# A change to a kernel

A Trainium2 kernel in Tile. Each change is traced through the code before it is run; then its result is given, and at the end why.

## The inputs

From the reference program:

~~~python
D_MODEL = 1024
BATCH = 1
SEQ = 256
DEPTH = 2
N_META = 16
CHUNK = 128
PAD = CHUNK - N_META
EPS = 1e-6
NEG_INF = -1e30
D_FF = 2816
FOX_HEADS = 8
FOX_DIM = 64
FOX_W = FOX_HEADS * FOX_DIM
GDN_HEADS = 4
GDN_DK = 128
GDN_DV = 128
GDN_CONV = 4
GDN_QKW = GDN_HEADS * GDN_DK
GDN_VW = GDN_HEADS * GDN_DV
GDN_QKV = 2 * GDN_QKW + GDN_VW
HYB_SIZES = (FOX_W, FOX_W, FOX_W, FOX_HEADS, GDN_QKV, GDN_HEADS, GDN_HEADS, GDN_VW)
HYB_IN = 3 * FOX_W + FOX_HEADS + GDN_QKV + 2 * GDN_HEADS + GDN_VW
MIX_W = FOX_W + GDN_VW
RWKV_HEAD = 64
RWKV_HEADS = D_MODEL // RWKV_HEAD
RWKV_DECAY_LORA = 64
RWKV_A_LORA = 64
RWKV_GATE_LORA = 160
RWKV_GN_EPS = 64e-5
_first_inputs = first_inputs
_narrow_inputs = first_inputs
ATTN_HEADS = 8
HEAD_DIM = 64
ATTN_W = ATTN_HEADS * 2 * HEAD_DIM
Q_BLOCK = 128
LRU_W = D_MODEL
LRU_BLOCKS = 8
LRU_BW = LRU_W // LRU_BLOCKS
LRU_C = 8.0
CONV_W = 4
N_BRANCH = 2
IN_COLS = 3 * ATTN_W + 2 * LRU_W + N_BRANCH * D_MODEL
PEER_HEADS = 8
N_KEYS = 128
def setup_inputs(seed=0):
    out = dict(first_inputs(seed))
    for name, value in second_inputs(seed + 1).items():
        if name != "x":
            out[name + "_2"] = value
    return out
def setup_inputs(seed=0):
    import zlib
    import numpy as np
    out = dict(_drawn_inputs(seed))
    spreads = {}
    factors = {'lambda_qk_2': 3.553,
     'subln_g_2': 29.877,
     'conv_b_2': 6.587,
     'gate_a_b_2': 23.674,
     'gate_x_b_2': 22.879}
    for name, (base, spread) in spreads.items():
        noise = np.random.default_rng([zlib.crc32(name.encode()), seed]).standard_normal(out[name].shape)
        drawn = base * np.exp(spread * noise) if base else spread * noise
        out[name] = __import__('jax').numpy.asarray(drawn.astype(out[name].dtype))
    for name, factor in factors.items():
        out[name] = (out[name] * factor).astype(out[name].dtype)
    return out
~~~

## The kernel

This version passes the check below. Parts that the changes do not touch are left out, as marked.

~~~python
import math
from contextlib import ExitStack, contextmanager
import numpy as np
import concourse.bass as bass
import concourse.tile as tile
from concourse import mybir
F32 = mybir.dt.float32
F32R = mybir.dt.float32r
BF16 = mybir.dt.bfloat16
U32 = mybir.dt.uint32
I32 = mybir.dt.int32
U8 = mybir.dt.uint8
AF = mybir.ActivationFunctionType
OP = mybir.AluOpType
AX = mybir.AxisListType
PSUM = bass.MemoryType.PSUM
P = 128
KT = 8
T1 = 272
NM = 16
# ... lines 21 to 23 left out
        self.tiles = tiles
# ... lines 25 to 28 left out
class Core:
    def __init__(self, tc, ctx, a):
        self.tc, self.nc, self.ctx, self.a = tc, tc.nc, ctx, a
        nc = self.nc
        self.cp = ctx.enter_context(tc.tile_pool(name="cp", bufs=1))
        self.wp = ctx.enter_context(tc.tile_pool(name="wp", bufs=2))
        self.xp = ctx.enter_context(tc.tile_pool(name="xp", bufs=2))
        self.tp = ctx.enter_context(tc.tile_pool(name="tp", bufs=3))
# ... lines 37 to 40 left out
        self.mhalf = self.cp.tile([P, 4], F32, name="mhalf")
        nc.gpsimd.memset(self.mhalf, -0.5)
        self.ident = self.cp.tile([P, P], F32, name="ident")
        nc.sync.dma_start(self.ident, a["consts"][:, COFF["id"][0] : COFF["id"][0] + P])
    def nm(self, s):
        self.n += 1
        return f"{s}_{self.n}"
    def pmm(self, shape=(P, 512), tag="mm", bufs=3):
        return self.ps.tile(list(shape), F32, name=self.nm(tag), tag=tag, bufs=bufs)
# ... lines 50 to 83 left out
    def split(self, src, T, tag, bufs=2):
# ... lines 85 to 90 left out
    def rstd(self, h, T, n, eps):
        nc = self.nc
        acc = self.tp.tile([P, T], F32, name=self.nm("sq"), tag="sqa", bufs=1)
        nc.scalar.activation(acc, h[0], AF.Square)
        for k in range(1, len(h)):
            sq = self.tp.tile([P, T], F32, name=self.nm("sq"), tag="sq", bufs=2)
# ... lines 97 to 99 left out
        tiles = TILES if T == T1 else tuple((t, P) for t in range(0, T, P))
# ... lines 101 to 105 left out
        r = self.tp.tile([P, T], F32, name=self.nm("rs"), tag="sqa", bufs=1)
# ... lines 107 to 116 left out
            d = self.tp.tile([P, P], F32, name=self.nm("dg"), tag="dg", bufs=2)
# ... lines 118 to 120 left out
    def rsqrt(self, r, m, t):
        V = self.nc.vector
        i = r.bitcast(I32)
        V.tensor_scalar(i, m.bitcast(I32), 1, None, op0=OP.logical_shift_right)
        V.tensor_scalar(i, i, -1, 0x5F3759DF, op0=OP.mult, op1=OP.add)
        for _ in range(3):
            V.scalar_tensor_tensor(t, m, -0.5, r, op0=OP.mult, op1=OP.mult)
            V.tensor_tensor(t, t, r, op=OP.mult)
            V.scalar_tensor_tensor(r, t, 1.5, r, op0=OP.add, op1=OP.mult)
    def prep(self, h, g, T, eps=1e-6):
# ... lines 131 to 144 left out
    def ffn(self, h, g, w_in, w_out, T, lo=0):
# ... lines 146 to 182 left out
def wblocks(w):
    K, M = w.shape
# ... lines 185 to 188 left out
    T, D = x.shape
# ... lines 190 to 197 left out
def const_array():
# ... lines 199 to 215 left out
    e2 = np.zeros((P, 8, 16))
# ... lines 217 to 237 left out
class Block1(Core):
# ... lines 239 to 262 left out
        nc.scalar.activation(e, e, AF.Exp, scale=-1.0)
# ... lines 264 to 275 left out
        nc, a, T = self.nc, self.a, T1
        with ExitStack() as ctx:
            self._hybrid(ctx, h, g)
    def _hybrid(self, ctx, h, g):
        nc, a, T = self.nc, self.a, T1
        hp = ctx.enter_context(self.tc.tile_pool(name=self.nm("hy"), bufs=1))
        V, S, G, M, TR = nc.vector, nc.scalar, nc.gpsimd, nc.tensor.matmul, nc.tensor.transpose
        nm, after, tick = self.nm, self.after, self.tick
        def ht(shape, name, dt=F32, tag=None, bufs=1):
            return hp.tile(list(shape), dt, name=nm(name), tag=tag or name, bufs=bufs)
        psm = lambda: self.pmm(tag="sm", bufs=4)
        ident, ones = self.ident, self.ones
# ... lines 288 to 300 left out
        V.tensor_scalar(r8, r, 0.125, None, op0=OP.mult)
        cw = self.cols_in(hp, a["hyb_conv"], 48)
        og = self.cols_in(hp, a["hyb_o_gain"], 1)
        V.tensor_scalar(og, og, 0.5, None, op0=OP.mult)
        bias = ht([P, 16], "bias")
        G.dma_start(bias, a["hyb_bias"].partition_broadcast(P))
        def bcast(p, rh, rl, j, n):
            M(p, selr[:n, j * P : j * P + P], rh, start=True, stop=False)
            M(p, selr[:n, j * P : j * P + P], rl, start=False, stop=True)
# ... lines 310 to 319 left out
        row, rowh, rowl = ht([12, T], "row"), ht([12, T], "rowh", F32R), ht([12, T], "rowl", F32R)
# ... lines 321 to 392 left out
        def conv(j):
# ... lines 394 to 406 left out
            if j < 8:
                sq = ht([P, T], "csq", bufs=2)
# ... lines 409 to 416 left out
        def factors():
            nt, rt = ht([P, 3, 8], "nt"), ht([P, 3, 8], "rt")
# ... lines 419 to 447 left out
        lt, at, Ns = ([ht([P, 4, n], f"{t}{i}") for i, (_, n) in enumerate(TILES)] for t in ("LT", "at", "nn"))
# ... lines 449 to 482 left out
        def fv(j, o):
            p = psm()
            for i, (t0, n) in enumerate(TILES[1:]):
                TR(p[:, i * P : (i + 1) * P], o[:, t0 : t0 + n], ident)
            TR(p[:16, 2 * P : 3 * P], o[:, :16], ident)
# ... lines 488 to 491 left out
        def gate(hd):
            p = proj(12 + hd)
            z = ht([P, T], "cy", bufs=2)
            V.tensor_tensor(z, p, r, op=OP.mult)
            th = ht([P, T], "cth", bufs=2)
            S.activation(th, z, AF.Tanh, scale=0.5)
            V.scalar_tensor_tensor(gz[:, hd], th, 1.0, z, op0=OP.add, op1=OP.mult)
# ... lines 499 to 504 left out
        for j in range(4):
            gate(j)
# ... lines 507 to 515 left out
        def recur():
            st = None
            for i, (t0, n) in enumerate(TILES):
                R = vb[i]
                if st is not None:
                    p = psm()
                    for hd in range(4):
                        M(p[:n, hd * P : (hd + 1) * P], kn[:, hd, t0 : t0 + n], st[:, hd], start=True, stop=True)
# ... lines 524 to 531 left out
                if i < 2:
                    u2 = ht([P, 4, P], "u2")
                    V.tensor_tensor(u2[:n], p[:n].rearrange("p (a b) -> p a b", a=4), el[:n, i].unsqueeze(2).to_broadcast([n, 4, P]), op=OP.mult)
                yield
                if i < 2:
# ... lines 537 to 539 left out
                    s2 = ht([P, 4, P], "st", bufs=2)
                    if st is None:
                        V.tensor_copy(s2.rearrange("p a b -> p (a b)"), ps)
                    else:
                        for hd in range(4):
                            V.scalar_tensor_tensor(s2[:, hd], st[:, hd], dl[:, i, hd : hd + 1], ps[:, hd * P : (hd + 1) * P], op0=OP.mult, op1=OP.add)
                p = psm()
                for hd in range(4):
                    if st is not None:
                        M(p[:, hd * n : (hd + 1) * n], st[:, hd], qd[:, hd, t0 : t0 + n], start=True, stop=False)
                    M(p[:, hd * n : (hd + 1) * n], u[:n, hd], at[i][:n, hd], start=st is None, stop=True)
                S.copy(o_g[:, :, t0 : t0 + n], p[:, : 4 * n].rearrange("p (a b) -> p a b", a=4))
                if i < 2:
                    st = s2
                attn.append(finish(i))
                yield
        def finish(i):
            t0, n = TILES[i]
            sl = slice(t0, t0 + n)
            sq = ht([P, 4, n], f"ivx{i}")
            S.activation(sq, o_g[:, :, sl], AF.Square)
            p = psm()
            for hd in range(4):
                M(p[:n, hd : hd + 1], sq[:, hd], ones[:, :1], start=True, stop=True)
            ns, rs = ht([P, 4], "ns"), ht([P, 4], "rs")
            V.tensor_scalar(ns[:n], p[:n, :4], 1.0 / P, 1e-6, op0=OP.mult, op1=OP.add)
            self.rsqrt(rs[:n], ns[:n], ht([P, 4], "rqt")[:n])
            yield
            d = ht([P, 4, n], f"ivt{i}")
            for hd in range(4):
                V.tensor_scalar(d[:n, hd], ident[:n, :n], rs[:n, hd : hd + 1], None, op0=OP.mult)
            p = psm()
            for hd in range(4):
                M(p[:, hd * n : (hd + 1) * n], ones[:n], d[:n, hd], start=True, stop=True)
            x = o_g[:, :, sl]
            V.tensor_tensor(x, x, p[:, : 4 * n].rearrange("p (a b) -> p a b", a=4), op=OP.mult)
            V.scalar_tensor_tensor(x, x, og, gz[:, :, sl], op0=OP.mult, op1=OP.mult)
            S.copy(oh[1][:, :, sl], x)
            V.tensor_tensor(ol[1][:, :, sl], x, oh[1][:, :, sl], op=OP.subtract)
            yield
        def attend(j, i):
# ... lines 581 to 584 left out
            ps = [self.pmm()[:n, :nk] for q in range(2)]
            for q, p in enumerate(ps):
                hd, b = 2 * j + q, slice(64 * q, 64 * q + 64)
# ... lines 588 to 594 left out
            V.tensor_tensor(mc[:n], mx[:n], c, op=OP.subtract)
            V.scalar_tensor_tensor(mc[:n], mc[:n], -1.0, c, op0=OP.mult, op1=OP.subtract)
            for q, p in enumerate(ps):
                S.activation(L[:n, q, :nk], p, AF.Exp, bias=mc[:n, q : q + 1], accum_out=sm[:n, q : q + 1])
# ... lines 599 to 605 left out
            for i2 in range(1, i + 1):
                for q in range(2):
                    c = (2 * (i2 - 1) + q) * P
                    TR(p[:, c : c + n], L[:n, q, TILES[i2][0] : TILES[i2][0] + P], ident[:n, :n])
# ... lines 610 to 612 left out
            for q in range(2):
                TR(p[:16, q * n : (q + 1) * n], L[:n, q, :16], ident[:n, :n])
# ... lines 615 to 617 left out
            for q in range(2):
                b = slice(64 * q, 64 * q + 64)
# ... lines 620 to 623 left out
            V.tensor_tensor(ol[0][:, j, t0:nk], p[:, :n], oh[0][:, j, t0:nk], op=OP.subtract)
# ... lines 625 to 639 left out
        while attn:
            for t in list(attn):
                if next(t, self) is self:
                    attn.remove(t)
        for m in range(KT):
            wh, wl = self.wload(a["hyb_w_out"][m], KT * P)
            p = self.pmm()
# ... lines 647 to 650 left out
    def cols_in(self, pool, src, n):
        t = pool.tile([P, n], F32, name=self.nm("col"))
        self.nc.sync.dma_start(t, src)
        return t
    def inverse(self, LT, N, Tt, X, mask, n, H, levels, psm):
        nc = self.nc
        V, S, M = nc.vector, nc.scalar, nc.tensor.matmul
        ident = self.ident[:n, :n]
        v3 = lambda p: p[:n, : H * n].rearrange("p (a b) -> p a b", a=H)
        mk = lambda b, t=0: mask[:n, (7 * t + b) * P : (7 * t + b) * P + n].unsqueeze(1).to_broadcast([n, H, n])
        def flip(dst, src):
            p = psm()
            for q in range(H):
                nc.tensor.transpose(p[:n, q * n : (q + 1) * n], src[:, q], ident)
            S.copy(dst, v3(p))
        S.copy(N, ident.unsqueeze(1).to_broadcast([n, H, n]))
# ... lines 667 to 687 left out
    def round(self, tasks):
        return [t for t in tasks if next(t, self) is not self]
    def together(self, tasks, width, until=None, aside=None, once=False):
        active = self.active
        while tasks or active:
            while tasks and len(active) < width:
                active.append(tasks.pop(0))
            for t in list(active):
                if next(t, self) is self:
                    active.remove(t)
            if aside is not None and next(aside, self) is self:
                aside = None
            if once or until is not None and until not in active and until not in tasks:
                break
        for _ in aside or ():
            pass
    def weave(self, *parts):
        parts = [[g, n, 0] for g, n in zip(parts[::2], parts[1::2])]
        while parts:
            t = min(parts, key=lambda t: (t[2] + 0.5) / t[1])
            t[2] += 1
            if next(t[0], self) is self:
# ... lines 710 to 713 left out
    def _rwkv(self, ctx, h, g):
        nc, a, T = self.nc, self.a, T1
        V, S, G, M, TR = nc.vector, nc.scalar, nc.gpsimd, nc.tensor.matmul, nc.tensor.transpose
        nm = self.nm
        psm = lambda: self.pmm(tag="sm", bufs=4)
        op_ = ctx.enter_context(self.tc.tile_pool(name=nm("ro"), bufs=1))
# ... lines 720 to 724 left out
        NT = 256
        C05 = math.exp(-0.5)
        ident = self.ident
        e2 = self.konst(op_, "e2")
# ... lines 729 to 734 left out
        col = lambda q, m: vec[:, q * KT + m : q * KT + m + 1]
        A0, KK, KA, RK, LW, LB, MU = range(7)
# ... lines 737 to 739 left out
        AR = [ot([P, 4, P], f"AR{m}") for m in range(8)]
        c0 = ot([P, 8, 3, 16], "c0")
        vf = [ot([P, T], f"v{m}") for m in range(8)]
# ... lines 743 to 745 left out
        bsum = [ot([16, NT], "bsum", F32R), ot([16, NT], "bsul", F32R)]
        def rows_split(src, n):
            x = ot([16, T], "rrh", F32R)[:, :n]
            y = ot([16, T], "rrl", F32R)[:, :n]
            S.copy(x, src)
            V.tensor_tensor(y, src, x, op=OP.subtract)
            return x, y
        def bcast(p, rh, rl, m):
            M(p, e2r[:, m * P : (m + 1) * P], rh, start=True, stop=False)
            M(p, e2r[:, m * P : (m + 1) * P], rl, start=False, stop=True)
# ... lines 756 to 759 left out
        def project(name, m, x, n0):
            wh, wl = self.wload(a[name][m], KT * P)
            p = self.pmm()
# ... lines 763 to 765 left out
        with ExitStack() as c1:
# ... lines 767 to 775 left out
            def mix(i, other, first=False):
                xh, xl = [], []
                for k in range(KT):
                    if first:
                        V.scalar_tensor_tensor(hn[k][:, 1:], h[k], g[:, k : k + 1], r, op0=OP.mult, op1=OP.mult)
                        (G if k % 3 == 2 else V).tensor_tensor(xx[k], hn[k][:, :T], hn[k][:, 1:], op=OP.subtract)
                    x = t1([P, T], "mx", bufs=2)
                    V.scalar_tensor_tensor(x, xx[k], col(MU + i, k), hn[k][:, 1:], op0=OP.mult, op1=OP.add)
# ... lines 784 to 789 left out
                    (V if k % 2 == 0 else G).tensor_tensor(q, x, p, op=OP.subtract)
# ... lines 791 to 801 left out
            def receptance(m):
                p = project("rwkv_w_r", m, xr, NM)
                S.copy(inner(AR[m]), c4(p))
# ... lines 805 to 812 left out
            V.tensor_tensor(thl, th, thh, op=OP.subtract)
# ... lines 814 to 819 left out
            V.tensor_tensor(hal, p[:64, :T], hah, op=OP.subtract)
# ... lines 821 to 823 left out
            def sigm(q):
                sl = slice(q * 512, q * 512 + 512)
                w2h, w2l = self.wload(a["rwkv_w2"][:, sl], 512, 65)
                res = []
                for i, (t0, n) in enumerate(TILES):
# ... lines 829 to 832 left out
                    S.activation(sg[:n], p[:n], AF.Tanh, scale=0.5)
                    V.tensor_scalar(sg[:n], sg[:n], 0.5, 0.5, op0=OP.mult, op1=OP.add)
                    S.copy(x[:n], sg[:n])
                    V.tensor_tensor(y[:n], sg[:n], x[:n], op=OP.subtract)
                    res.append((x, y))
                a2h, a2l = self.wload(a["rwkv_a2"][:, sl], 512, 64)
                aas = []
                for m in range(4):
                    ms = slice(m * P, (m + 1) * P)
# ... lines 842 to 844 left out
                    S.activation(aa, pa[:, :T], AF.Tanh, scale=0.5, bias=ha0[:, q * 4 + m : q * 4 + m + 1])
# ... lines 846 to 856 left out
            pg = [lora("rwkv_g1a", 128, xg, NM), lora("rwkv_g1b", 32, xg, NM)]
            for q, (p, n) in enumerate(zip(pg, (128, 32))):
                s = t1([P, 512], "sg")
                S.activation(s[:n, :NT], p[:n, :NT], AF.Tanh, scale=0.5)
                V.tensor_scalar(s[:n, :NT], s[:n, :NT], 0.5, 0.5, op0=OP.mult, op1=OP.add)
                S.copy(gh[:n, q], s[:n, :NT])
                V.tensor_tensor(gl[:n, q], s[:n, :NT], gh[:n, q], op=OP.subtract)
            pn = self.pmm(tag="acc", bufs=1)
            for m in range(KT):
                if m == 4:
                    sg, aas = sigm(1)
                mq = slice(m % 4 * P, (m % 4 + 1) * P)
# ... lines 869 to 875 left out
                pv = pe.rearrange("p (i k y) -> p k i y", i=2, k=2)
                v2 = lambda t: t[:, NM:].rearrange("p (i y) -> p i y", i=2)
                for d, k, sgn in ((ei, 0, -C05), (ee, 1, -C05), (en, 0, C05)):
                    S.activation(v2(d), pv[:, k], AF.Exp, scale=sgn)
                    S.activation(d[:, :NM], p0[:, 16 * k : 16 * k + 16], AF.Exp, scale=sgn)
# ... lines 881 to 883 left out
                S.activation(kr, pk, AF.Copy, scale=col(KK, m))
                sq = t1([P, T], "ksq")
                S.activation(sq, kr, AF.Square)
                M(pn[:48, :T], e2[:, m * 80 + 32 : m * 80 + 80], sq, start=m == 0, stop=False)
                t = t1([P, T], "kt")
                V.tensor_scalar(t, aa, 1.0, col(KA, m), op0=OP.subtract, op1=OP.mult)
# ... lines 890 to 896 left out
                x = lambda t: c4(t[:, NM:])
                for i in range(2):
                    V.scalar_tensor_tensor(outer(AR[m])[:, i], x(kr)[:, i], -1.0, x(ee)[:, i], op0=OP.mult, op1=OP.mult)
                G.tensor_tensor(outer(BK[m]), x(aa), x(en), op=OP.mult)
                V.tensor_tensor(inner(BK[m]), x(k2), x(en), op=OP.mult)
                V.scalar_tensor_tensor(c4(rk), inner(AR[m]), col(RK, m), x(k2), op0=OP.mult, op1=OP.mult)
                V.tensor_tensor(inner(AR[m]), inner(AR[m]), x(ei), op=OP.mult)
                M(pn[:48, NM:T], e2[:, m * 80 : m * 80 + 48], rk, start=False, stop=m == KT - 1)
            ns, rs, rt = t1([65, T], "th")[:16], t1([P, T], "ksq")[:16], t1([P, T], "kt")[:16]
            V.tensor_scalar(ns, pn[:16, :T], 1e-6, None, op0=OP.add)
            S.copy(bsum[0], pn[32:48, NM:T])
            V.tensor_tensor(bsum[1], pn[32:48, NM:T], bsum[0], op=OP.subtract)
            xv = mix(3, True)
            self.rsqrt(rs, ns, rt)
            rh, rl = rows_split(rs, T)
        with ExitStack() as c2_:
            p2 = c2_.enter_context(self.tc.tile_pool(name=nm("r2"), bufs=1))
            t2 = mk(p2)
            mask = self.masks(p2)
            gm = self.konst(p2, "gm")
            for m in range(KT):
                p = psm()
                bcast(p[:, :T], rh, rl, m)
                V.tensor_tensor(c0[:, m, 0:3:2], c0[:, m, 0:3:2], p[:, :NM].unsqueeze(1).to_broadcast([P, 2, NM]), op=OP.mult)
                for t in (AR, BK):
                    x = outer(t[m])
                    V.tensor_tensor(x, x, c4(p[:, NM:T]), op=OP.mult)
            def value(m):
                S.copy(vf[m], project("rwkv_w_v", m, xv, 0))
            hs = lambda s: (s % 8, 64 * (s // 8))
            LTs = [t2([P, 4, P], f"LT{q}") for q in range(3)]
# ... lines 928 to 930 left out
            def scratch(tag="N", bufs=6):
                turn[0] = (turn[0] + 1) % 3
                q = turn[0]
                return LTs[q], t2([P, 4, P], tag, bufs=bufs), t2([P, 4, P], f"Tt{q}"), t2([P, 4, P], f"X{q}")
            LK = t2([P, 16, 16], "LK0")[32:48]
            gts, Nfs = {1: [[], []], 2: [[], []]}, {1: [], 2: []}
            def first():
                LT, N, Tt, X = scratch("st", 2)
                LT = t2([P, 4, P], "G0", bufs=6)
                Nfs[0] = N
                for r_ in range(2):
# ... lines 942 to 944 left out
                    for e in range(8):
                        b0 = 64 * r_
                        q, j = 32 * (e % 4), e // 4
                        M(p[q : q + 16, j * P + q : j * P + q + 16], c0[b0 : b0 + 64, e, 0], c0[b0 : b0 + 64, e, 2], start=True, stop=True)
                        M(pk[32:48, e * 16 : (e + 1) * 16], c0[b0 : b0 + 64, e, 1], c0[b0 : b0 + 64, e, 2], start=True, stop=True)
                    S.copy(LT[:, 2 * r_ : 2 * r_ + 2].rearrange("p a b -> p (a b)"), p[:, :256])
                    V.tensor_tensor(LK[:, 8 * r_ : 8 * r_ + 8], pk[32:48, :128].rearrange("p (a b) -> p a b", a=8), gm[32:48, 32:48].unsqueeze(1).to_broadcast([16, 8, 16]), op=OP.mult)
                yield
                yield from self.inverse(LT, N, Tt, X, mask, P, 4, 4, psm)
            def products(i, b):
                LT, N, Tt, X = scratch()
                Nfs[i].append(N)
                for c in range(2):
                    ch = 2 * (i - 1) + c
                    p = psm()
                    for q in range(4):
                        m, b0 = hs(4 * b + q)
                        M(p[:, q * P : (q + 1) * P], BK[m][b0 : b0 + 64, ch], AR[m][b0 : b0 + 64, ch], start=True, stop=True)
                    x = t2([P, 4, P], f"G{c}", bufs=6)
                    V.tensor_tensor(x, p.rearrange("p (a b) -> p a b", a=4), gm[:, c * P : (c + 1) * P].unsqueeze(1).to_broadcast([P, 4, P]), op=OP.mult)
                    s = slice(64 * c, 64 * c + 64)
                    S.copy(LT[s, :, s], x[s, :, s])
                    gts[i][c].append(x)
                yield
                yield from self.inverse(LT, N, Tt, X, mask, P, 4, 6, psm)
            vcol = lambda s: slice((s % 8) * P + 64 * (s // 8), (s % 8) * P + 64 * (s // 8) + 64)
            def values():
                for m in range(KT):
                    value(m)
                    yield
                    yield
            ws = {i: [products(i, b) for b in range(4)] for i in (1, 2)}
            tasks = [first()] + ws[1] + ws[2][:2]
# ... lines 978 to 983 stand in the diff
                G.memset(UV[:32], 0.0)
                G.memset(bk[:32], 0.0)
                for m in range(0, 8, 4):
                    p = psm()
                    for q in range(4):
                        M(p[32:48, q * P : (q + 1) * P], vf[m + q][:, :NM], ident, start=True, stop=True)
                    S.copy(V0[:, m * P : (m + 4) * P], p[32:48])
                    for x, sl in enumerate((slice(0, 16), slice(32, 48))):
                        p = psm()
                        for q in range(4):
                            M(p[sl, q * P : (q + 1) * P], c0[:, m + q, x], ident, start=True, stop=True)
                        V.tensor_copy(bk[sl, m : m + 4].rearrange("p a b -> p (a b)"), p[sl])
                yield
                Z0 = t2([P, 16, 64], "Z")[:, :4]
                G.memset(Z0, 0.0)
                p = psm()
                for hd in range(16):
                    q, j = 32 * (hd % 4), hd // 4
                    M(p[q : q + 16, j * 64 : (j + 1) * 64], LK[:, hd], V0[:, vcol(hd)], start=True, stop=True)
                for q in range(4):
                    S.copy(Z0[32 * q : 32 * q + 16].rearrange("p a b -> p (a b)"), p[32 * q : 32 * q + 16, :256])
                yield
                for f in range(2):
                    p = psm()
                    for hd in range(8 * f, 8 * f + 8):
                        q, j = 32 * (hd % 4), hd // 4
                        M(p[:16, (hd % 8) * 64 : (hd % 8 + 1) * 64], Nfs[0][:, j, q : q + 16], Z0[:, j], start=True, stop=True)
                    S.copy(U0.rearrange("p (m r y) -> p r m y", m=8, r=2)[:, f], p[:16].rearrange("p (m y) -> p m y", m=8))
                yield
                st = t2([P, 4, P], "st", bufs=2).rearrange("p a (b c) -> p (a b) c", b=2)
                p = psm()
                for hd in range(16):
                    m, b0 = hs(hd)
                    M(p[b0 : b0 + 64, m * 64 : (m + 1) * 64], bk[:48, m, b0 : b0 + 64], UV[:48, vcol(hd)], start=True, stop=True)
                V.tensor_tensor(st, p.rearrange("p (a b) -> p a b", a=8), pc[:, 0].unsqueeze(2).to_broadcast([P, 8, 64]), op=OP.mult)
# ... lines 1019 to 1025 stand in the diff
                    p = psm()
                    for q in range(4):
                        v = vf[4 * f + q]
                        M(p[64:, q * P : (q + 1) * P], v[:, t0 : t0 + 64], ident, start=True, stop=True)
                        TR(p[:64, q * P : (q + 1) * P], v[:, t0 + 64 : t0 + P], ident)
                    for r_ in range(2):
                        pp = p.rearrange("p (a r b) -> p r a b", a=4, r=2)[:, r_]
                        S.copy(UV[0][64:, 8 * r_ + 4 * f : 8 * r_ + 4 * f + 4], pp[64:])
                        S.copy(UV[1][:64, 8 * r_ + 4 * f : 8 * r_ + 4 * f + 4], pp[:64])
                yield
                Z = t2([P, 16, 64], "Z")
                for c in range(2):
                    us, vs = slice(64 * c, 64 * c + 64), slice(64 - 64 * c, 128 - 64 * c)
                    for f in range(2):
                        p = psm()
                        for q in range(8):
                            hd = 8 * f + q
                            M(p[us, q * 64 : (q + 1) * 64], gt[c][hd // 4][vs, hd % 4, us], UV[c][vs, hd], start=True, stop=True)
                        S.copy(Z[us, 8 * f : 8 * f + 8].rearrange("p a b -> p (a b)"), p[us])
                yield
                for c in range(2):
                    st = state[-1]
                    ch = 2 * (i - 1) + c
                    uo, vo = 64 * c, 64 * (1 - c)
                    us, vs = slice(uo, uo + 64), slice(vo, vo + 64)
                    for f in range(2):
                        p = psm()
                        for q in range(8):
                            m, b0 = hs(8 * f + q)
                            M(p[us, q * 64 : (q + 1) * 64], AR[m][b0 : b0 + 64, ch, us], st[b0 : b0 + 64, m], start=True, stop=True)
                        zz = Z[us, 8 * f : 8 * f + 8].rearrange("p a b -> p (a b)")
                        V.tensor_tensor(zz, p[us], zz, op=OP.add)
                    yield
                    for f in range(2):
                        p = psm()
                        for q in range(8):
                            hd = 8 * f + q
                            M(p[us, q * 64 : (q + 1) * 64], Nf[hd // 4][us, hd % 4, us], Z[us, hd], start=True, stop=True)
                        (S.copy if f else V.tensor_copy)(UV[c][us, 8 * f : 8 * f + 8].rearrange("p a b -> p (a b)"), p[us])
                    yield
                    if ch < 3:
                        bt = t2([P, 8, P], "bt")
                        for f in range(2):
                            p = psm()
                            for q in range(4):
                                TR(p[:, q * P : (q + 1) * P], BK[4 * f + q][:, ch], ident)
                            S.copy(bt[:, 4 * f : 4 * f + 4].rearrange("p a b -> p (a b)"), p)
                        ps = psm()
                        for hd in range(16):
                            m, b0 = hs(hd)
                            M(ps[b0 : b0 + 64, m * 64 : (m + 1) * 64], bt[:, m, b0 : b0 + 64], UV[c][:, hd], start=True, stop=True)
                        s2 = t2([P, 4, P], "st", bufs=2).rearrange("p a (b c) -> p (a b) c", b=2)
                        V.tensor_tensor(s2, ps.rearrange("p (a b) -> p a b", a=8), st, op=OP.add)
# ... lines 1079 to 1127 stand in the diff
                g2 = [self.wload(a["rwkv_g2a"], 1024), self.wload(a["rwkv_g2b"], 1024, 32)]
                for m in range(8):
                    ms = slice(m * P, (m + 1) * P)
                    p = self.pmm()
                    self.mm3(p[:, :NT], g2[0][0][:, ms], g2[0][1][:, ms], gh[:, 0], gl[:, 0], True, False)
                    self.mm3(p[:, :NT], g2[1][0][:, ms], g2[1][1][:, ms], gh[:32, 1], gl[:32, 1], False, True)
                    t = self.xp.tile([P, T], F32, name=nm("gg"), tag=f"xh{m}", bufs=1)[:, :NT]
                    S.copy(t, p[:, :NT])
                    gg.append(t)
                    yield
            def then(*gens):
                for t in gens:
                    yield from t
            head = then(start(), chunks(1))
# ... lines 1142 to 1151 stand in the diff
            oh, ol = [], []
            for m in range(8):
                x, l = t3([P, NT], f"oh{m}", F32R), t3([P, NT], f"ol{m}", F32R)
                S.copy(x, y[m])
                V.tensor_tensor(l, y[m], x, op=OP.subtract)
                oh.append(x)
                ol.append(l)
            for m in range(KT):
                wh, wl = self.wload(a["rwkv_w_o"][m], KT * P)
                p = self.pmm()
                for k in range(KT):
                    self.mm3(p[:, :NT], wh[:, k * P : (k + 1) * P], wl[:, k * P : (k + 1) * P], oh[k], ol[k], k == 0, k == KT - 1)
                V.tensor_tensor(h[m][:, NM:], p[:, :NT], h[m][:, NM:], op=OP.add)
def blocks(w):
    return wblocks(w).reshape(w.shape[1] // P, P, w.shape[0])
def lay_hyb(w_in, fox_bf, conv, a_log, dt_bias, o_gain, w_out):
    q = w_in
    small = np.concatenate([q[:, 1536:1544], q[:, 3080:3088]], 1)
    big = np.concatenate([q[:, 1544:3080], q[:, 3088:3600], q[:, 0:1536]], 1)
    return {
        "hyb_small": small.reshape(8, P, 16).transpose(1, 0, 2).reshape(P, 128),
        "hyb_w": blocks(big),
        "hyb_bias": np.concatenate([fox_bf, dt_bias, a_log]),
        "hyb_conv": conv.reshape(4, 12, P).transpose(2, 0, 1).reshape(P, 48),
        "hyb_o_gain": o_gain[:, None],
        "hyb_w_out": blocks(w_out),
# ... lines 1178 to 1200 left out
class Norm:
    def __init__(self, core, x, g, b, eps, scale=1.0):
        self.scale = scale
# ... lines 1204 to 1206 left out
        self.st = core.tp.tile([P, 2, KT, 6], F32, name=core.nm("bst"), tag="sqa", bufs=1)
# ... lines 1208 to 1210 left out
    def add(self, k):
        nc, g = self.c.nc, self.g[:, k : k + 1]
        h, l = self.tiles(k)
        if self.b is not None:
            for n, v, f in ((0, self.g, 1.0), (1, self.b, self.scale)):
                e, v = slice(T2 + n, T2 + n + 1), v[:, k : k + 1]
                nc.scalar.activation(h[:, e], v, AF.Copy, scale=f)
                nc.vector.scalar_tensor_tensor(l[:, e], v, f, h[:, e], op0=OP.mult, op1=OP.subtract)
        nc.scalar.activation(h[:, :T2], self.x[k], AF.Copy, scale=g)
        nc.vector.scalar_tensor_tensor(l[:, :T2], self.x[k], g, h[:, :T2], op0=OP.mult, op1=OP.subtract)
        self.h.append(h)
        self.l.append(l)
    def stats(self, k):
        c = self.c
        if k % 2 == 0:
            self.p = c.pmm(tag="sm", bufs=4)
        for i in range(2):
            t = self.p[:, (2 * (k % 2) + i) * P : (2 * (k % 2) + i + 1) * P]
            c.nc.tensor.transpose(t, self.x[k][:, i * P : (i + 1) * P], c.ident)
            c.nc.vector.bn_stats(self.st[:, i, k], t)
    def rows(self):
        c, nc = self.c, self.c.nc
        mv = c.tp.tile([P, 2, 2], F32, name=c.nm("mv"), tag="rs_m", bufs=2)
        for i in range(2):
            nc.vector.bn_aggr(mv[:, i], self.st[:, i].rearrange("p a b -> p (a b)"))
        m, v = mv[:, :, 0], mv[:, :, 1]
        if self.b is None:
            sq = c.tp.tile([P, 2], F32, name=c.nm("mv"), tag="rs_m", bufs=2)
            nc.vector.tensor_tensor(sq, m, m, op=OP.mult)
            nc.vector.scalar_tensor_tensor(v, v, self.eps, sq, op0=OP.add, op1=OP.add)
        else:
            nc.vector.tensor_scalar(v, v, self.eps, None, op0=OP.add)
        nc.gpsimd.tensor_tensor(v, v, c.mhalf[:, :2], op=OP.pow)
        p = c.pmm(tag="sm", bufs=4)
        self.d = []
        for n in range(1 if self.b is None else 0, 2):
            for i in range(2):
                d = c.tp.tile([P, P], F32, name=c.nm("dg"), tag="dg", bufs=2)
                nc.vector.tensor_scalar(d, c.ident, mv[:, i, n : n + 1], 2 * n - 1.0, op0=OP.mult, op1=OP.mult)
                nc.tensor.matmul(p[:, (2 * n + i) * P : (2 * n + i + 1) * P], c.ones, d, start=True, stop=True)
        r = []
        for n in range(2):
            r.append(c.tp.tile([P, T1], F32, name=c.nm("sq"), tag="sq", bufs=2)[:, :T2])
# ... lines 1254 to 1256 left out
    def product(self, src, acc):
# ... lines 1258 to 1260 left out
        p = c.pmm(tag="acc", bufs=1) if acc else c.pmm()
        for k in range(KT):
            s = slice(k * P, (k + 1) * P)
            c.mm3(p[:, : self.n], wh[:, s], wl[:, s], self.h[k], self.l[k], k == 0, k == KT - 1)
        return p[:, : self.n]
    def value(self, p, t, f):
        c, nc = self.c, self.c.nc
        if self.b is None:
            nc.vector.tensor_tensor(t, p, self.r, op=OP.mult)
            return nc.scalar.activation(t, t, f, scale=self.scale)
        w = c.tp.tile([P, 2], F32, name=c.nm("wgb"), tag="wgb", bufs=2)
# ... lines 1272 to 1274 left out
        return nc.scalar.activation(t, t, f, scale=self.scale, bias=w[:, 1:2])
# ... lines 1276 to 1280 left out
    def gained(self, k):
        x, g = self.x[k], self.g[:, k : k + 1]
        if self.b is None:
            self.c.nc.scalar.activation(x, x, AF.Copy, scale=g)
        else:
            self.c.nc.scalar.activation(x, x, AF.Identity, scale=g, bias=self.b[:, k : k + 1])
    def done(self):
# ... lines 1288 to 1290 left out
        for k in range(KT):
            h, l = self.tiles(k)
            nc.scalar.copy(h, self.x[k])
            nc.vector.tensor_tensor(l, self.x[k], h, op=OP.subtract)
# ... lines 1295 to 1297 left out
    def lead(self, srcs, use, then, first=KT - 1):
        c, n = self.c, len(srcs)
        ps = []
        for j, src in enumerate(srcs):
# ... lines 1302 to 1318 left out
        c.ahead.append(c.wload(then, KT * P))
        return self.done()
class Block2(Block1):
# ... lines 1322 to 1327 left out
    def _mixer(self, ctx, x, norm, l, lam_init):
        nc, a, T = self.nc, self.a, T2
        V, S, G, M, TR = nc.vector, nc.scalar, nc.gpsimd, nc.tensor.matmul, nc.tensor.transpose
        nm = self.nm
# ... lines 1332 to 1334 left out
        psm = lambda: self.pmm(tag="sm", bufs=4)
        ident = self.ident
        gt = ht([P, 16, T], "gt")
        order = [q for m in range(KT) for q in (m, 8 + m)]
        LEAD = 8
        xh, xl = norm.lead([a[f"m{l}_w_in"][40 + q] for q in order[:LEAD]], lambda j, p: norm.value(p, gt[:, order[j]], AF.Tanh), a[f"m{l}_w_v"][0][:, :1024], 0 if l else KT - 1)
        self.vectors(l)
        vec = self.cols_in(mp, a[f"m{l}_vec"], 8 * 8 + 1)
        col = lambda q, m: vec[:, 1 + q * KT + m : 2 + q * KT + m]
# ... lines 1344 to 1348 left out
        after, tick, due = self.after, self.tick, self.due
        def block(name, j, yh, yl):
            tick()
            wh, wl = self.wload(a[name][j], KT * P)
            p = self.pmm()
# ... lines 1354 to 1357 left out
        def split(t, tag, bufs=1):
            p, q = ht([P, T], tag + "h", F32R, bufs), ht([P, T], tag + "l", F32R, bufs)
            S.copy(p, t)
            V.tensor_tensor(q, t, p, op=OP.subtract)
            return p, q
        def konsts():
# ... lines 1364 to 1370 left out
            for hd in range(8):
                S.activation(slope[:, hd], ident, AF.Copy, scale=2.0 ** (2 - hd))
        def lambdas():
# ... lines 1374 to 1377 left out
            V.tensor_tensor(nlam, ls[:, 1:2], ls[:, 0:1], op=OP.subtract)
# ... lines 1379 to 1385 left out
        def gates(q):
# ... lines 1387 to 1389 left out
            V.tensor_tensor(gw[2 * q + 1], w, gw[2 * q], op=OP.subtract)
# ... lines 1391 to 1394 left out
        at = ht([P, 8, T], "at")
        ut = ht([P, 8, T], "ut")
        st = ht([P, 8, T], "st")
        def lru(m):
            ms = slice(m * P, (m + 1) * P)
# ... lines 1400 to 1403 left out
            S.activation(y, xp[:, :T], AF.Identity, scale=col(CW, m), bias=col(CB, m))
            for t in range(1, 4):
                V.scalar_tensor_tensor(y, xp[:, t : t + T], col(CW + t, m), y, op0=OP.mult, op1=OP.add)
            yh, yl = split(y, "cs", 2)
            def inner():
# ... lines 1409 to 1412 left out
                s, a0 = st[:, m], at[:, m]
                S.activation(r, p[:, :T], AF.Abs, bias=col(GA, m))
                S.activation(r, r, AF.Tanh, scale=0.5)
                S.activation(i, p[:, :T], AF.Relu, scale=-1.0, bias=hb[:, m : m + 1])
                S.activation(i, i, AF.Exp, scale=-1.0)
                V.scalar_tensor_tensor(r, r, 1.0, i, op0=OP.add, op1=OP.mult)
                S.activation(s, r, AF.Tanh, scale=cs[:, 0, m : m + 1])
                S.activation(a0, r, AF.Exp, scale=cs[:, 1, m : m + 1])
                S.activation(i, p[:, T:], AF.Tanh, scale=0.5, bias=hb[:, KT + m : KT + m + 1])
# ... lines 1422 to 1424 left out
                V.scalar_tensor_tensor(i, i, 2.0, r, op0=OP.subtract, op1=OP.mult)
# ... lines 1426 to 1430 left out
        def scan(m0):
            if m0 < 4:
                for m in (2 * m0, 2 * m0 + 2):
                    with self.tc.issue_after(last[0].ins):
                        last[0] = S.activation(st[:, m : m + 2], st[:, m : m + 2], AF.Sqrt, scale=0.25)
            if m0 == 0:
                G.memset(at[:, :, 0:1], 0.0)
            G.memset(st[:, m0 : m0 + 2, 0:1], 0.5)
            for m in (m0, m0 + 1):
                V.scalar_tensor_tensor(st[:, m], at[:, m], 1.0, st[:, m], op0=OP.add, op1=OP.mult)
                V.tensor_tensor(ut[:, m], st[:, m], ut[:, m], op=OP.mult)
                V.tensor_tensor_scan(ut[:, m], at[:, m], ut[:, m], 0.0, op0=OP.mult, op1=OP.add)
        ya = [ht([P, T], f"ya{hd}") for hd in range(8)]
        def values(j):
            tick()
            w = [self.wload(a[f"m{l}_w_v"][j][:, f * 1024 : (f + 1) * 1024], 1024) for f in range(2)]
            p = self.pmm()
            for i in range(2):
                ts = slice(i * P, (i + 1) * P)
                for q in range(KT):
                    ws = slice(q % 4 * T, (q % 4 + 1) * T)
# ... lines 1452 to 1459 left out
        def norms(hd, sq):
            if hd in (0, 6):
                pn.append(self.pmm(tag="acc", bufs=1))
            for i in range(2):
                M(pn[-1][:, 8 * i + hd : 8 * i + hd + 1], sq[:, i * P : (i + 1) * P], self.ones[:, :1], start=True, stop=True)
            if hd in (5, 7):
                n0 = 0 if hd == 5 else 6
                ns, rs = ht([P, 2, 8], "ns"), ht([P, 2, 8], "rs")
                G.memset(rs, 0.0)
                w = lambda t: t[:, :, n0 : hd + 1]
                V.tensor_scalar(w(ns), w(pn[-1][:, :16].rearrange("p (a b) -> p a b", a=2)), 1.0 / P, 1e-6, op0=OP.mult, op1=OP.add)
                self.rsqrt(w(rs), w(ns), w(ht([P, 2, 8], "rqt")))
                p = psm()
                for i in range(2):
                    TR(p[:8, i * P : (i + 1) * P], rs[:, i], ident)
                rh, rl = ht([8, T], "rsh", F32R), ht([8, T], "rsl", F32R)
                S.copy(rh, p[:8, :T])
                V.tensor_tensor(rl, p[:8, :T], rh, op=OP.subtract)
                for n, q in enumerate(range(6) if hd == 5 else (6, 7)):
# ... lines 1479 to 1485 left out
        def head(hd, vt):
            vs = slice(hd % 2 * P, hd % 2 * P + P)
# ... lines 1488 to 1490 left out
            def logits(i):
# ... lines 1492 to 1495 left out
                for c, p in enumerate(ps):
                    cc = slice(64 * c, 64 * c + 64)
# ... lines 1498 to 1501 left out
                for c in range(2):
                    S.activation(L[:, c, :nk], ps[c], AF.Exp, scale=0.125, bias=mx[:, c : c + 1], accum_out=sm[:, c : c + 1])
# ... lines 1504 to 1508 left out
            def flip(i, L):
                p = psm()
                for i2 in range(i + 1):
                    TR(p[:, i2 * P : (i2 + 1) * P], L[:, 0, i2 * P : (i2 + 1) * P], ident)
# ... lines 1513 to 1515 left out
            def outs(i, A):
                p = psm()
                for i2 in range(i + 1):
                    M(p[:, :P], vt[:, i2, vs], A[:, i2], start=i2 == 0, stop=i2 == i)
                V.tensor_copy(ya[hd][:, i * P : (i + 1) * P], p[:, :P])
                if i:
                    sq = ht([P, T], "sq")
                    S.activation(sq, ya[hd], AF.Square)
                    after(1, lambda: norms(hd, sq))
# ... lines 1525 to 1527 left out
        def gate(q):
            last[0] = S.activation(gt[:, q], proj(40 + q), AF.Tanh, scale=0.5)
        for m in range(KT):
# ... lines 1531 to 1534 left out
            for q in order[max(2 * m, LEAD) : 2 * m + 2] if m < 6 else order[12:] if m == 7 else ():
                gate(q)
# ... lines 1537 to 1552 left out
        for m in range(KT):
            g0, g1 = gt[:, m], gt[:, 8 + m]
# ... lines 1555 to 1560 left out
            S.activation(p, g0, AF.Copy, scale=0.5)
            V.scalar_tensor_tensor(q, g0, 0.5, p, op0=OP.mult, op1=OP.subtract)
# ... lines 1563 to 1574 left out
    def _peer(self, ctx, x, norm, l, out):
        nc, a, T = self.nc, self.a, T2
        V, S, G, M, TR = nc.vector, nc.scalar, nc.gpsimd, nc.tensor.matmul, nc.tensor.transpose
        nm = self.nm
# ... lines 1579 to 1581 left out
        psm = lambda: self.pmm(tag="sm", bufs=4)
        ident = self.ident
# ... lines 1584 to 1606 left out
        def led(j, p):
            if j < 2:
                subkeys()
            norm.value(p, qs(j), AF.Identity)
# ... lines 1611 to 1613 left out
        def step():
            i = next(steps, -1)
            if i >= 0:
                while len(gens) <= i:
                    gens.append(topk(len(gens)))
                with self.behind():
                    next(gens[i])
        v16 = [carve(c, [16, 16]) for c in (75, 102)]
        x16 = [carve(c, [16, 16], U32) for c in (76, 103)]
        def query(j):
            self.tick()
            wh, wl = self.wload(a[f"p{l}_wq"][j], 1024)
            p = self.pmm()
# ... lines 1627 to 1638 left out
        def topk(i):
            b0 = (75, 102)[i]
            cand = carve(b0 + 2, [8, 50])
            t16, c16, d1 = carve(b0 + 4, [8, 16]), carve(b0 + 5, [8, 16], U32), carve(b0 + 6, [8, 15])
            xf, mx = carve(b0 + 7, [16, 16]), carve(b0 + 8, [8])
            cf, bf, ef = (carve(b0 + 8, [4, 8, 16])[:, n] for n in range(1, 4))
            ge, pr, p15 = carve(85, [8, 16, 15]), carve(93, [8, 16, 16]), carve(93, [8, 16, 15])
            pairs = [slice(q, q + 2) for q in range(0, 8, 2)]
            bc = lambda t, n: t.unsqueeze(2).to_broadcast([P, 8, n])
            sl = slice(i * P, (i + 1) * P)
# ... lines 1649 to 1747 left out
        po = []
# ... lines 1749 to 1774 left out
        def last():
            parts = [outs(c) for c in (NB - 2, NB - 1)]
            mv = [carve(17 + 2 * i, [2]) for i in range(2)]
            for i in range(2):
                st = carve(16 + 2 * i, [2, 6])
# ... lines 1780 to 1905 left out
~~~

## The check

Each version is built for the chip and then run in the instruction-level simulator with its race detector on. The run must end, and the outputs must be finite and agree with the reference within bounds. A version can fail by a data race, a semaphore race, a deadlock, NaN or inf, wrong values, a read of memory that it has not written, or a refusal by the build. The simulator fills memory that was never written with NaN and refuses most reads of bytes that still belong to an earlier tile. Tile gives a tile its slot at its first write; tiles of one tag take their slots in the order in which the code first writes them, while other ready work may be reordered; a deadlock over slots is found when the kernel is built.

## Change 1, to the kernel above

~~~diff
--- before.py
+++ after.py
@@ -978,6 +978,7 @@
             self.together(tasks, 3, ws[1][3], values())
             y = [self.xp.tile([P, T], F32, name=nm("y"), tag=f"xl{m}", bufs=1)[:, :NT] for m in range(8)]
             state = []
+            Ys = [t2([P, 1024], f"Y{i}") for i in range(2)]
             def start():
                 UV, bk = t2([P, 1024], "UV0"), t2([P, 8, P], "bt")
                 U0, V0 = UV[:16], UV[32:48]
@@ -1019,7 +1020,7 @@
                 state.append(st)
                 yield
             def chunks(i):
-                gt, Nf = gts[i], Nfs[i]
+                gt, Nf, Y = gts[i], Nfs[i], Ys[i - 1]
                 UV = [t2([P, 16, 64], f"UV{c}") for c in range(2)]
                 t0 = TILES[i][0]
                 for f in range(2):
@@ -1079,49 +1080,57 @@
                         V.tensor_tensor(s2, s2, pc[:, 1 + ch].unsqueeze(2).to_broadcast([P, 8, 64]), op=OP.mult)
                         state.append(s2)
                         yield
+                    for r_ in range(2):
+                        p = psm()
+                        for hd in range(8 * r_, 8 * r_ + 8):
+                            m, b0 = hs(hd)
+                            po = p[vs, m * 64 : m * 64 + 64]
+                            M(po, gt[c][hd // 4][:, hd % 4, vs], UV[c][:, hd], start=True, stop=False)
+                            M(po, AR[m][b0 : b0 + 64, ch, vs], st[b0 : b0 + 64, m], start=False, stop=True)
+                        (V.tensor_copy if r_ else S.copy)(Y.rearrange("p (m r y) -> p r m y", m=8, r=2)[vs, r_], p[vs].rearrange("p (m y) -> p m y", m=8))
+                    yield
+            def bonus(i):
+                sl = slice((i - 1) * P, i * P)
+                for m in range(8):
                     p = psm()
-                    for hd in range(16):
-                        m, b0 = hs(hd)
-                        po = p[b0 : b0 + 64, m * 64 : (m + 1) * 64]
-                        M(po, UV[c][:, hd], gt[c][hd // 4][:, hd % 4, vs], start=True, stop=False)
-                        M(po, st[b0 : b0 + 64, m], AR[m][b0 : b0 + 64, ch, vs], start=False, stop=True)
-                    for m in range(8):
-                        S.copy(y[m][:, ch * 64 : (ch + 1) * 64], p[:, m * 64 : (m + 1) * 64])
-                    yield
-            def finish(i):
-                sl = slice((i - 1) * P, i * P)
-                pm = psm()
-                for m in range(8):
-                    M(pm[:16, :P], e2[:, m * 80 + 32 : m * 80 + 48], y[m][:, sl], start=m == 0, stop=m == 7)
-                mr = t2([P, 256], "LK0")[:16, :P]
-                V.tensor_scalar(mr, pm[:16, :P], 1.0 / 64, None, op0=OP.mult)
-                mh, ml = rows_split(mr, P)
-                pv = psm()
-                for m in range(8):
-                    p = self.pmm()
-                    bcast(p[:, :P], mh, ml, m)
-                    V.tensor_tensor(y[m][:, sl], y[m][:, sl], p[:, :P], op=OP.subtract)
-                    sq = self.tp.tile([P, T], F32, name=nm("sq"), tag="sq", bufs=2)[:, :P]
-                    S.activation(sq, y[m][:, sl], AF.Square)
-                    M(pv[:16, :P], e2[:, m * 80 + 32 : m * 80 + 48], sq, start=m == 0, stop=m == 7)
+                    bcast(p[:, :P], bsum[0][:, sl], bsum[1][:, sl], m)
+                    v = vf[m][:, NM:][:, sl]
+                    V.tensor_tensor(v, v, p[:, :P], op=OP.mult)
                     if m % 2:
                         yield
-                vr, rt = t2([P, 256], "LK0")[:16], t2([16, P], "rt")
-                vr, rv = vr[:, :P], vr[:, P:]
-                V.tensor_scalar(vr, pv[:16, :P], 1.0 / 64, 64e-5, op0=OP.mult, op1=OP.add)
-                self.rsqrt(rv, vr, rt)
-                vh, vl = rows_split(rv, P)
-                for m in range(8):
-                    pb = self.pmm()
-                    bcast(pb[:, :P], bsum[0][:, sl], bsum[1][:, sl], m)
-                    bo = t2([P, P], "bo", bufs=2)
-                    V.tensor_tensor(bo, vf[m][:, NM:][:, sl], pb[:, :P], op=OP.mult)
+            def finish(i):
+                sl, Y = slice((i - 1) * P, i * P), Ys[i - 1]
+                st, mv = t2([P, 16, 6], "gst"), t2([P, 16, 2], "gmv")
+                hd = lambda s: Y[:, 64 * s : 64 * s + 64]
+                for f in range(2):
+                    for s in range(8 * f, 8 * f + 8):
+                        V.bn_stats(st[:, s], hd(s))
+                    for s in range(8 * f, 8 * f + 8):
+                        V.bn_aggr(mv[:, s], st[:, s])
+                    yield
+                mean, rs, nm_ = mv[:, :, 0], mv[:, :, 1], t2([P, 16], "gnm")
+                V.tensor_scalar(rs, rs, 64e-5, None, op0=OP.add)
+                G.tensor_tensor(rs, rs, self.mhalf[:, :1].to_broadcast([P, 16]), op=OP.pow)
+                V.scalar_tensor_tensor(nm_, mean, -1.0, rs, op0=OP.mult, op1=OP.mult)
+                yield
+                for s in range(16):
+                    if s % 2:
+                        S.activation(hd(s), hd(s), AF.Identity, scale=rs[:, s : s + 1], bias=nm_[:, s : s + 1])
+                    else:
+                        V.tensor_scalar(hd(s), hd(s), mean[:, s : s + 1], rs[:, s : s + 1], op0=OP.subtract, op1=OP.mult)
+                    if s % 4 == 3:
+                        yield
+                for f in range(2):
                     p = psm()
-                    bcast(p[:, :P], vh, vl, m)
-                    t = self.tp.tile([P, P], F32, name=nm("t"), tag="dg", bufs=2)
-                    V.tensor_tensor(t, y[m][:, sl], p[:, :P], op=OP.mult)
-                    V.scalar_tensor_tensor(t, t, col(LW, m), bo, op0=OP.mult, op1=OP.add)
-                    V.scalar_tensor_tensor(y[m][:, sl], t, col(LB, m), gg[m][:, sl], op0=OP.add, op1=OP.mult)
+                    for q in range(4):
+                        for c in range(2):
+                            vs = slice(64 - 64 * c, 128 - 64 * c)
+                            TR(p[:, q * P + 64 * c : q * P + 64 * c + 64], Y[vs, (4 * f + q) * P : (4 * f + q + 1) * P], ident[vs, vs])
+                    for q in range(4):
+                        m = 4 * f + q
+                        t = self.tp.tile([P, P], F32, name=nm("t"), tag="dg", bufs=2)
+                        V.scalar_tensor_tensor(t, p[:, q * P : (q + 1) * P], col(LW, m), vf[m][:, NM:][:, sl], op0=OP.mult, op1=OP.add)
+                        V.scalar_tensor_tensor(y[m][:, sl], t, col(LB, m), gg[m][:, sl], op0=OP.add, op1=OP.mult)
                     yield
             gg = []
             def gate():
@@ -1142,10 +1151,12 @@
             for _ in head:
                 self.together(tasks, 3, once=True)
             tasks += ws[2][2:]
-            self.together(tasks, 3, None, then(gate(), finish(1)))
-            for _ in chunks(2):
-                pass
-            for _ in finish(2):
+            self.together(tasks, 3, None, then(gate(), bonus(1), finish(1)))
+            late = bonus(2)
+            for n, _ in enumerate(chunks(2)):
+                if n:
+                    next(late, None)
+            for _ in then(late, finish(2)):
                 pass
         with ExitStack() as c3:
             t3 = mk(c3.enter_context(self.tc.tile_pool(name=nm("r3"), bufs=1)))
~~~

### Trace

1. The hunks, in order.
- Hunk 1 adds `Ys`, two SBUF tiles [128, 1024] fp32 in pool `p2`, tags `Y0` and `Y1`.
- Hunk 2 binds `Y = Ys[i - 1]` in `chunks(i)`.
- Hunk 3a swaps the operands of the output matmuls, uses one `psm()` tile per `r_`, writes `p[vs, m*64:+64]` and copies into `Y` instead of `y[m]`.
- Hunk 3b adds `bonus(i)`, which scales `vf[m]` in place from `psm()` tiles.
- Hunk 3c rewrites `finish(i)`: `bn_stats`, `bn_aggr`, GpSimd `pow`, in-place normalising, transposes into `psm()`. New tags are `gst`, `gmv`, `gnm`; `bo`, `rt` and the reuse of `LK0` go.
- Hunk 4 puts `bonus(1)` before `finish(1)` and interleaves `bonus(2)` with `chunks(2)`.

2. Shapes of the swapped matmuls. A matmul gives `lhsT.T @ rhs`. The old pair gave [64 values, 64 tokens]. The new first matmul has `lhsT = gt[..][:, hd % 4, vs]` [128, 64] and `rhs = UV[c][:, hd]` [128, 64], giving [64 tokens, 64 values], the exact transpose. The second has `AR[m][b0:b0+64, ch, vs]` and `st[b0:b0+64, m]`, both starting at partition `b0`. The output starts at partition 64 for c=0 and 0 for c=1, both legal column tiles. `st` is still bound at the top of the `c` trip, so the state before the update is read.

3. Do the accumulation flags survive? For `r_=0`, hd=0: `start=True` clears the bits of the bank on the two quadrants of `vs` and writes columns 0..63, and the second matmul adds. hd=1 clears again and writes 64..127, but hd=0's group is closed and only bits are cleared. hd=15 (`r_=1`, m=7) writes 448..511 of the second tile. Each group ends before the next opens.

4. Row tiles in one bank. The Trainium skill, "PSUM — Partial Sum Buffer", says that two TensorE writes from different row tiles of one tiling mode into one bank and quadrant collide. Within one `p` the 64-row matmuls all use `b0 = 64 * r_`, since `hs(hd)` gives `64 * (hd // 8)`. They alternate with full 128-row matmuls, which share array rows with them and belong to another tiling. The split by `r_` closes this site.

5. Layout of `Y`. `"p (m r y) -> p r m y"` puts head (m, r) at columns `m*128 + r*64`. `hd(s)` covers `64*s`, so s = 2m + r is one head per slice: s=0 is (0,0), s=7 is (3,1), s=15 is (7,1). c=0 fills partitions 64..127 and c=1 fills 0..63, so all of `Y` is written by the end of `chunks(i)`, before `finish(i)` is traced. ScalarE reads the `r_=0` tile and VectorE the `r_=1` tile, which are different banks.

6. Statistics. `bn_stats` on [128, 64] writes 6 values and `bn_aggr` writes mean and variance into `mv[:, s]`, all 16 before `mean` and `rs` are read. Adding 64e-5 and raising to -0.5 matches the old `rsqrt` of variance plus `RWKV_GN_EPS`. The GpSimd operands are SBUF only, and `mhalf` is written by `memset` in `Core.__init__`. Odd s computes `x*rs + (-mean*rs)`, even s `(x - mean)*rs`, the same quantity. Both pointer scalars are fp32 and start at partition 0. Whether a stride-0 `to_broadcast` input is accepted on GpSimd, the Trainium skill does not say; this stays open as a possible refusal.

7. Does `bonus(i)` overwrite `vf` before a raw read? `bonus(1)` scales columns 16..143. `start()` reads columns 0..15 and `chunks(1)` reads its tile inside `head`, which is drained earlier. `chunks(2)` reads `v[:, t0:t0+128]`; `TILES` is left out, but `T1 = 272` and `NM = 16` give 144..271, apart from `bonus(1)`. Those reads all stand before the first `yield`. At n=0 `if n:` skips `late`, so `bonus(2)` first advances after the reads are traced. `chunks(2)` yields 2 + 4 + 3 = 9 times, giving 8 advances for 4 yields, and `next(late, None)` absorbs the rest. The bonus is applied once per half.

8. The final formula. `t = p*LW + bonus`, then `y = (t + LB)*gg`, as before with `bo` replaced by the scaled `vf`. `gg` is filled by `gate()` ahead of `finish(1)` in `then`. `y[m][:, sl]` is now first written here, for both halves, before `oh`/`ol` read it.

9. The new transposes. `TR(p[:, q*P + 64*c : +64], Y[vs, ...], ident[vs, vs])` takes [64 tokens, 128 channels] to [128, 64], with chunk c=0 in the first 64 columns, which is the right token order. The trips for f=0:
- q=0, c=0: `vs` = 64..127, output columns 0..63, partitions 0..127.
- q=0, c=1: `vs` = 0..63, columns 64..127, partitions 0..127.
- q=1, c=0: 64..127 again, columns 128..191.
- q=3, c=1: 0..63, columns 448..511.

All eight go into one `p = psm()`, [128, 512] fp32, 2048 bytes a partition, exactly one bank.

10. Do these collide? The Trainium skill, "TensorE: Matmul & The Clock Gate", says a transpose is a matmul, that the row tile follows the operands' start partition, and that matmuls in distinct row groups run concurrently. Here consecutive transposes alternate between rows 64..127 and rows 0..63, two row tiles of the same 64-row tiling. Each writes all four quadrants of the same bank, 64 fp32 columns wide. Different columns do not separate them, as the rule goes by bank and quadrant. They complete in program order but overlap in flight. Tile gives two TensorE instructions queue order only, and no `yield` or other instruction stands between c=0 and c=1. The passing code splits such cases by tile: `first()` takes its products per `r_`, and `chunks` takes one `psm()` per `f`, which fixes `b0`. This site has no such split, so the conflict arises at f=0, q=0 of `finish(1)` on every schedule.

11. Space and slots. `Ys` add 8192 bytes a partition, `gst` 384, `gmv` 128, `gnm` 64; `bo` frees 1024 and `rt` 512. The net growth is about 7 KiB. The other pools are left out, so the total cannot be formed. Each new `psm()` tile is consumed before its generator yields, so tag `sm` with 4 slots holds none across a switch. `gst`, `gmv` and `gnm` of `finish(1)` are released before `finish(2)` writes them. Removing the `LK0` and `rows_split` uses drops slot waits only.

12. Weighing. Values, write-before-read and slots close in steps 2 to 8 and 11. A refusal for space or for the broadcast operand would come first, but neither follows from a printed line. The pair of transposes from different row tiles into one bank in `finish` is certain on every schedule. The forecast is a PSUM bank conflict reported as a data race at the first two transposes of `finish(1)`.

Verdict before the run: it fails with a data race (chance of passing: 14 in 100).

### Result

The version failed with a data race.

~~~text
PsumBankConflict: PSUM bank conflict (core 0): PE WRITE(sm_3069_14593) and the earlier PE WRITE(sm_3069_14593) both use PSUM bank 1, partitions 0-31, and nothing orders them: the earlier instruction is PE instruction #8055 and engine PE is only synchronized with PE instructions through #8046. PSUM collision: two Tensor Engine matmuls from different row tiles (stationary operands at SBUF partitions 64 and 0, tiling mode 64x128) write the same PSUM bank quadrant (partitions 0-127 and 0-127) without ordering. The PE array runs different row tiles of one tiling mode concurrently; on trn2 this is NRT error 1004 (PSUM_COLLISION) at 4 or more fp32 columns per matmul and silently wrong sums at 1-2 columns.
Prior Instruction I-14594 :  PE Matmult out=[dt.float32@sm_3069_14593_set:[[512, 128], [1, 64]]] in=[dt.float32@ident_74_set+8256:[[128, 64], [1, 64]], dt.float32@Y0_2930_13736_set+65536:[[1024, 64], [1, 128]]] start_tensor_calc=True stop_tensor_calc=True is_transpose=True tile_size=(64, 128) tile_position=(64, 0) 
Current Instruction I-14595 :  PE Matmult out=[dt.float32@sm_3069_14593_set+64:[[512, 128], [1, 64]]] in=[dt.float32@ident_74_set:[[128, 64], [1, 64]], dt.float32@Y0_2930_13736_set:[[1024, 64], [1, 128]]] start_tensor_calc=True stop_tensor_calc=True is_transpose=True tile_size=(64, 128) tile_position=(0, 0) 
~~~

## Trying a fix

Step 10 found this. Prior I-14594 reads `Y0` from partition 64, current I-14595 from partition 0, both in mode 64x128, both into `sm_3069_14593`. One row tile per bank is a repair here; contracting all 128 rows against `ident[:, vs]` supplies it and keeps the token order.

~~~diff
--- before.py
+++ after.py
@@ -1126,5 +1126,5 @@
                         for c in range(2):
                             vs = slice(64 - 64 * c, 128 - 64 * c)
-                            TR(p[:, q * P + 64 * c : q * P + 64 * c + 64], Y[vs, (4 * f + q) * P : (4 * f + q + 1) * P], ident[vs, vs])
+                            M(p[:, q * P + 64 * c : q * P + 64 * c + 64], Y[:, (4 * f + q) * P : (4 * f + q + 1) * P], ident[:, vs], start=True, stop=True)
                     for q in range(4):
                         m = 4 * f + q
~~~

Every product in this bank now starts at partition 0 and spans 128 rows, so no second row tile exists. Columns of `ident[:, vs]` select tokens 64..127 for c=0 and 0..63 for c=1, as before. Both halves of `Y` are written and finite, and closed groups lose only bits to `start=True`. Space and slots stay equal. The remaining risk is a later fault in `finish` or `chunks(2)`, or the bounds, that this conflict hid. Chance of passing: 87 in 100.

The patched version passed the check.

The pass confirms the row-tile cause and the values within bounds; the patched version was not run on a chip. It cures the fault with no added order and gives up only transpose mode and the two 64-row tiles that could overlap. "select tokens 64..127 for c=0" is false: partitions 64..127 of `Y` hold the first 64 tokens of the block, and the second 64 lie on 0..63. The other printed loops show no second place to mend.

## Why change 1 failed

The rule, stated alike by the message and the Trainium skill, "PSUM — Partial Sum Buffer": different row tiles of one tiling mode may not write one bank quadrant unordered. The reported pair writes disjoint columns, so those do not help, and the same queue does not keep them apart.

Before the change, `finish` had no transposes, and the 64-row output matmuls of `chunks` wrote `p[b0 : b0 + 64]` from operands at the same `b0`, so the two row tiles stayed in different quadrants.

A chip would be harmed: that page reports error 1004 at 4 or more fp32 columns, and these transposes write 64 (not run on a chip here).

The trace in hindsight. Steps 9 and 10 decided it, and both hold: they listed the trips with their start partitions and placed the fault at the first two transposes of `finish(1)`. The counts hold too: 9 yields in `chunks(2)`, 8 advances, and growth of 8192 + 576 − 1536 = 7232 bytes.

Step 7 inferred columns 144..271 with `TILES` left out, step 11 could not total the space, and step 4's claim about mixed tilings goes past the rule it cites, which speaks of one tiling mode. The build accepted the space and the GpSimd `to_broadcast` operand, and the patched version keeps both, the alternating matmuls of step 4 and `bonus`. That settles them for the check only.

To carry over. When a change adds matmuls or transposes on operand slices that fill only part of the array's rows, list each one's tiling mode, operand start partition, PSUM tile and output quadrants. Two from different row tiles of one tiling mode writing the same quadrant of one PSUM bank collide even at disjoint columns, unless something orders them.
